# A change to a kernel

A Trainium2 kernel in raw Bass. Each change is traced through the code before it is run; then its result is given, and at the end why.

## The inputs

From the reference program:

~~~python
D_MODEL = 1024
BATCH = 1
SEQ = 512
DEPTH = 1
DEC_BATCH = 8
DEC_SEQ = 8
PAST_LEN = 2048
PAGE_SIZE = 128
A_HEADS = 4
A_KDIM = 128
A_VDIM = 128
A_WIDTH = A_HEADS * A_KDIM
A_CHUNK = 64
B_HEADS = 8
B_HEAD_DIM = 64
B_WIDTH = B_HEADS * B_HEAD_DIM
MOBA_BLOCK = 256
MOBA_TOPK = 3
MOBA_QBLOCK = 64
ROT_DIM = B_HEAD_DIM // 4
ROPE_THETA = 500000.0
N_GROUPS = 4
EXPERTS_PER_GROUP = 8
N_EXPERTS = N_GROUPS * EXPERTS_PER_GROUP
EXPERT_TOPK = 2
D_EXPERT = D_MODEL // 2
MOE_ROWS = 128
IN_WIDTH = 4 * A_WIDTH + 3 * B_WIDTH + 2 * D_MODEL
NORM_EPS = 1e-6
kernel_name = 'hybrid_hgrn2_moba_hmoe_step'
F32 = jnp.float32
_drawn_inputs = setup_inputs
def setup_inputs(seed: int = 0) -> dict:
    key = jax.random.key(seed)
    ks = jax.random.split(key, 32)
    n_pages = PAST_LEN // PAGE_SIZE
    n_pool = (DEC_BATCH * n_pages * 5) // 4
    nrm = lambda k, shape, s: jax.random.normal(k, shape, jnp.float32) * s
    return {
        'x_prompt': nrm(ks[0], (BATCH, SEQ, D_MODEL), 1.0),
        'x_sample': nrm(ks[1], (DEC_BATCH, DEC_SEQ, D_MODEL), 1.0),
        'c_prompt': nrm(ks[2], (BATCH, D_MODEL), 1.0),
        'c_sample': nrm(ks[3], (DEC_BATCH, D_MODEL), 1.0),
        'cache_k': nrm(ks[4], (DEPTH, n_pool, B_HEADS, PAGE_SIZE, B_HEAD_DIM), 1.0),
        'cache_v': nrm(ks[5], (DEPTH, n_pool, B_HEADS, PAGE_SIZE, B_HEAD_DIM), 1.0),
        'state_hgrn': nrm(ks[6], (DEPTH, DEC_BATCH, A_HEADS, A_KDIM, A_VDIM), 0.3),
        'page_table': jax.random.permutation(ks[7], n_pool)[:DEC_BATCH * n_pages]
                      .reshape(DEC_BATCH, n_pages).astype(jnp.int32),
        'w_ada': nrm(ks[8], (DEPTH, D_MODEL, 6 * D_MODEL), D_MODEL ** -0.5),
        'b_ada': nrm(ks[9], (DEPTH, 6 * D_MODEL), 0.01),
        'norm_mix': 1.0 + nrm(ks[10], (DEPTH, D_MODEL), 0.02),
        'norm_ffn': 1.0 + nrm(ks[11], (DEPTH, D_MODEL), 0.02),
        'w_in': nrm(ks[12], (DEPTH, D_MODEL, IN_WIDTH), D_MODEL ** -0.5),
        'hgrn_lb_logits': nrm(ks[13], (DEPTH + 1, A_WIDTH), 0.5),
        'hgrn_norm': 1.0 + nrm(ks[14], (DEPTH, A_VDIM), 0.02),
        'w_proj_a': nrm(ks[15], (DEPTH, A_WIDTH, D_MODEL), A_WIDTH ** -0.5),
        'w_proj_b': nrm(ks[16], (DEPTH, B_WIDTH, D_MODEL), B_WIDTH ** -0.5),
        'w_out': nrm(ks[17], (DEPTH, D_MODEL, D_MODEL), D_MODEL ** -0.5),
        'w_group': nrm(ks[18], (DEPTH, D_MODEL, N_GROUPS), D_MODEL ** -0.5),
        'b_group': nrm(ks[19], (DEPTH, N_GROUPS), 0.01),
        'w_expert_router': nrm(ks[20], (DEPTH, N_GROUPS, D_MODEL, EXPERTS_PER_GROUP), D_MODEL ** -0.5),
        'b_expert_router': nrm(ks[21], (DEPTH, N_GROUPS, EXPERTS_PER_GROUP), 0.01),
        'w_gate': nrm(ks[22], (DEPTH, N_EXPERTS, D_MODEL, D_EXPERT), D_MODEL ** -0.5),
        'w_up': nrm(ks[23], (DEPTH, N_EXPERTS, D_MODEL, D_EXPERT), D_MODEL ** -0.5),
        'w_down': nrm(ks[24], (DEPTH, N_EXPERTS, D_EXPERT, D_MODEL), D_EXPERT ** -0.5),
        'norm_final': 1.0 + nrm(ks[25], (D_MODEL,), 0.02),
    }
def setup_inputs(seed=0):
    import zlib
    import numpy as np
    out = dict(_drawn_inputs(seed))
    spreads = {}
    factors = {'b_expert_router': 7.419, 'norm_final': 21.558, 'hgrn_norm': 2.896, 'b_group': 3.455}
    for name, (base, spread) in spreads.items():
        noise = np.random.default_rng([zlib.crc32(name.encode()), seed]).standard_normal(out[name].shape)
        drawn = base * np.exp(spread * noise) if base else spread * noise
        out[name] = __import__('jax').numpy.asarray(drawn.astype(out[name].dtype))
    for name, factor in factors.items():
        out[name] = (out[name] * factor).astype(out[name].dtype)
    return out
~~~

## The kernel

This version passes the check below. Parts that the changes do not touch are left out, as marked.

~~~python
from contextlib import ExitStack
import concourse.bass as bass
from concourse import mybir
F32 = mybir.dt.float32
I32 = mybir.dt.int32
ALU = mybir.AluOpType
ACT = mybir.ActivationFunctionType
AX = mybir.AxisListType.X
P = 128
D = 1024
KD = D // P
SEQ = 512
# ... lines 13 to 16 left out
PT_ = SEQ // P
NT = PT_ + 1
NCOND = 1 + NSEQ
AH = 4
BH = 8
DH = 64
# ... lines 23 to 31 left out
ROWS = 32
PASSES = CAP // ROWS
# ... lines 34 to 45 left out
LEVELS = (64, 32, 16, 8, 4, 2, 1)
NL = len(LEVELS)
CONST = {}
# ... lines 49 to 59 left out
def part(t, at, *dims):
    n = 1
    for d in dims:
        n *= d
    v = t[:, at:at + n]
    if len(dims) == 1:
        return v
    names = "abcde"[:len(dims)]
    return v.rearrange("p (" + " ".join(names) + ") -> p " + " ".join(names), **dict(zip(names, dims)))
def bass_hybrid_step(nc, x_prompt, x_sample, c_prompt, c_sample, cache_k, cache_v, state_hgrn, page_table,
# ... lines 70 to 74 left out
    with ExitStack() as ctx:
        def sb(name, cols, dt=F32):
            return ctx.enter_context(nc.sbuf_tensor(name, [P, cols], dt))
        def sem(name):
            return ctx.enter_context(nc.semaphore(name))
        ps = [ctx.enter_context(nc.psum_tensor(f"bank{i}", [P, 512], F32)) for i in range(8)]
        arena = sb("arena", 6 * CHUNK + 4608 + 5120 + 17408)
        ringA = 0
        SC = 4 * CHUNK
        HT = 6 * CHUNK
        XR = HT + 4608
        QF = XR + 5120
        AG = QF + 4608
        BQ = AG + 5120
        ring = [part(arena, ringA + s * CHUNK, CHUNK) for s in range(6)]
        hT = part(arena, HT, KD, T)
        xr = part(arena, XR, NT, D)
# ... lines 92 to 96 left out
        bq, bk, bv = bqkv
# ... lines 98 to 103 left out
        attnT = part(arena, XR, AH, T)
        logf = part(arena, XR + 2304, AH, T)
        kdT = part(arena, XR + 2304, AH, NT, 128)
        oa = part(arena, SC, NT, 512)
        stP = part(arena, SC + 2560, AH, 128)
        st0 = [part(arena, SC + 3072 + 1024 * i, NSEQ, 128) for i in range(2)]
        st1 = [part(arena, SC + 5120 + 1024 * i, NSEQ, 128) for i in range(2)]
        vbd = [part(arena, SC + 7168, NSEQ, 128), part(arena, QF + 2304 + 1152, NSEQ, 128)]
        qbd = [part(arena, QF + 2304 + 576 * i, NSEQ, 72) for i in range(2)]
        qbd64 = [part(arena, QF + 2304 + 576 * i, NSEQ, NSMP) for i in range(2)]
# ... lines 114 to 119 stand in the diff
        ob = part(arena, SC + 2048, NT, 512)
        qz = part(arena, BQ, NSEQ, BH, 32)
        keyT = [part(arena, XR + 1024 + 2048 * n, 4, 512) for n in range(2)]
        snew = [part(arena, SC + 7680 + 64 * i, 64) for i in range(2)]
        pnewT = part(arena, SC + 7936, 128)
        gseq = [part(arena, SC + 4352, KD, NSMP), part(arena, BQ + 720, KD, NSMP)]
        S = [part(arena, SC + a, 4, 4, P) for a in (4608, 2048)]
        accS = part(arena, SC + 6656, 4, 4, DH)
        PT = part(arena, SC, 4, 2 * BH, 4, TS)
        gated = part(arena, AG, KD, T)
        pa_w = part(arena, BQ + 2560, 4, D)
        ga_w = [[part(arena, at, 4, P) for at in two] for two in ((XR, XR + 512), (BQ + 2048, BQ + 6656))]
# ... lines 132 to 138 left out
        hs = [part(arena, BQ + 128 * q, 2, 2 * ROWS) for q in range(PASSES)]
# ... lines 140 to 145 left out
        C = {}
        for n, (a, k) in CONST.items():
            if a < KEPT:
                C[n] = cst[:, a:a + k]
            elif a < ATTN[1]:
                C[n] = part(arena, AG + 4608 + a - ATTN[0], k)
            elif a < ROUTE[1]:
                C[n] = part(arena, ROUTER + 324 + a - ROUTE[0], k)
        ident, ones, before = C["ident"], C["ones"], C["before"]
# ... lines 155 to 170 left out
        mx = sb("mx", 40)
        sm = sb("sm", 40)
        amx = part(arena, XR + 4480, 40)
# ... lines 174 to 186 left out
        def S_(*names):
            return [sem(n) for n in names]
        c_in, xin, lvl_in, wr_in, attn_in = S_(
# ... lines 190 to 200 left out
        for what, slot in zip(plan, slots):
            filled[slot] += 128 if what[0] in ("k", "v") else 16
            where[what] = (slot, filled[slot], taken[slot])
            loads.append((what, *where[what]))
            taken[slot] += 1
# ... lines 206 to 212 stand in the diff
                                                "kd_copied")
        o_mm, s_mm, s_up, o_ev = S_("o_done", "state_product", "state_ready", "o_copied")
        vb_r, so_mm, sn_mm, sn_r, so_t = S_(
            "v_and_q_blocked", "so_done", "new_state_product",
            "new_state_ready", "so_copied")
        hs_r, hq_r, oa_r, oat_mm, oat_r = S_("o_squares", "o_std", "oa_ready", "oa_transposed", "oaT_ready")
        rope_r, qkt_mm, qkt_r = S_("rope_ready", "qk_transposed", "qkT_ready")
        sc_mm, mx_r, ex_r, pt_mm, pt_r, pv_mm, ob_r = S_("scores_done", "max_ready", "probs_ready", "probs_transposed",
                                                       "probsT_ready", "pv_done", "ob_rows")
        key_mm, keyA, keyD, ss_ev = S_("keys_transposed", "keysT_a", "keysT_b", "sscores_copied")
        nw_mm, sb_r, sp_r, pn_r, sT_mm, sTA, sTD, nT_mm, nT_r = S_(
            "new_scores", "sbias_ready", "sprobs_ready", "sprobs_normed", "sprobs_turned", "sprobsT_a", "sprobsT_b",
            "newprobs_turned", "newprobsT_ready")
        spv, accA, accD, of_mm, ot_r = S_("spv_done", "outputs_copied_a", "outputs_copied_b", "ofold_done", "ob_sample_ready")
        obt_mm, obt_r = S_("ob_transposed", "obT_ready")
        g_mm, g_r, pr_mm, mg_r, bc_mm, bc_r, y_mm, x2_r, xin2 = S_(
            "gates_done", "gates_ready", "branch_done", "merged_ready", "gatebc_done", "gatebc_ready", "y_done",
            "x2_ready", "x_again")
        h2b_mm, h2b_r, h2_out, lg_mm = S_("h2_turned", "h2_rows_ready", "h2_stored", "logits_and_ranks_done")
        rt_a, rt_b, oh_r, tb_mm, tb_r = S_("route_max", "route_exp",
                                                      "onehot_ready", "table_done", "table_ready")
        lt_r = sem("turned_logits_copied")
        g_cl, xt2, xtA, xtD, sl, hd, yA = S_(
# ... lines 236 to 239 left out
        gu_ev, hid_mm = S_("gate_up_copied", "gate_up_turned")
# ... lines 241 to 244 left out
        kv_out, g2_mm, g2_r = S_("kv_stored", "gate2_done", "gate2_ready")
        nrm = sem("norm_scale")
        yin = [sem(f"y_in{t}") for t in range(NT)]
        fin_w, fin_a, fin_s, fin_v = S_("choices_summed", "final_sums_and_last_rows", "final_std_and_scaled_rows", "final_prompt_rows")
        epsv = sm[:, 0:1]
        rows_out = sem("final_rows_stored")
        sn_t, clamped = S_("snew_ready", "page_numbers_clamped")
        pa_in, ga_mm, ga_s, pa_mm, pa_d = S_(
            "proj_a_in", "gate_a_done", "gate_a_sigmoid", "branch_a_done", "branch_a_gated")
        ga_in = [sem(f"gate_a_weights{i}") for i in range(2)]
        h_a, mod_r = S_("hT_prompt_ready", "modulation_and_f_ready")
        ada_cp, ada_t = S_("mod_rows_copied", "mod_turned")
        qdup_r, gseq_r, y_r = S_("sample_queries_spread", "gates_spread", "y_taken")
        qks = sem("sample_scores_done")
        sbias, ssum, soff, bm8, rank8 = (blk[:, a:a + 9] for a in (0, 9, 18, 36, 45))
        bs16 = [mx[:, 16 * i:16 * i + 16] for i in range(2)]
        bs8 = mx[:, 32:40]
# ... lines 262 to 264 left out
        bmp = sm[:, 8:24]
        gt8, eq8 = (part(arena, SC + 7808 + a, 8, 8) for a in (0, 64))
        ybuf = [part(arena, 2 * D * t, 2 * D) for t in range(NT)]
        fgain = part(arena, XR, D)
        weight_of = [part(arena, XR + D + P * c, P) for c in range(2 * NT)]
# ... lines 270 to 281 left out
            return part(arena, rt_at[0] - n, *dims)
        lg = rt(NT, 36)
        rexp = rt(NT, 5)
        def unit_of(v):
            return v // NL * (NL + 1) + v % NL + 1
# ... lines 287 to 295 stand in the diff
                in_units += [(c, x[:, m, cols]) for cols in HALVES]
        for c, x in ((4, bq), (5, bk), (2, ai), (3, ag), (6, bv)):
            in_units += [(c, x[0:(P if t < PT_ else NSMP), t, :]) for t in range(NT)]
        in_bank = [u % 4 + (4 if u >= 16 else 0) for u in range(len(in_units))]
        EARLY, PRODUCTS = 19, AH * (NL + 1)
# ... lines 301 to 303 left out
        def load_pages(eng, what):
# ... lines 305 to 307 left out
            vals = ring[slot].rearrange("p (n h c) -> p n h c", n=2, h=BH)
# ... lines 309 to 329 left out
        def _(sp):
# ... lines 331 to 349 left out
            for what, slot, f, n in loads[2:]:
# ... lines 351 to 360 left out
                if what[0] == "ada":
                    src = weights(w_ada[0][:, what[1] * 512:(what[1] + 1) * 512])
                    sp.dma_start(slot_view(slot, 8, 512), src).then_inc(fill[slot], 16)
                elif what[0] == "in":
                    src = weights(w_in[0][:, what[1] * 512:(what[1] + 1) * 512])
                    sp.dma_start(slot_view(slot, 8, 512), src).then_inc(fill[slot], 16)
# ... lines 367 to 370 left out
                elif what[0] == "pb":
                    src = weights(w_proj_b[0])
                    sp.dma_start(slot_view(slot, 4, D), src).then_inc(fill[slot], 16)
                elif what[0] == "out":
                    src = weights(w_out[0][:, what[1] * 512:(what[1] + 1) * 512])
                    sp.dma_start(slot_view(slot, 8, 512), src).then_inc(fill[slot], 16)
# ... lines 377 to 396 left out
            sp.dma_start(fgain, norm_final.unsqueeze(0).to_broadcast([P, D])).then_inc(c_in, 16)
# ... lines 398 to 420 left out
        def _(g):
            g.wait_ge(h_r, KD + 1)
            g.wait_ge(h_a, KD + 1)
            cos = C["cos"].rearrange("p (t f) -> p t f", f=8)
            sin = C["sin"].rearrange("p (t f) -> p t f", f=8)
            def rotate(x, t):
                r, gtt = rows(t), g.tensor_tensor
                x3 = x[0:r, t, :].rearrange("p (h c) -> p h c", c=DH)
                x1, x2 = x3[:, :, 0:8], x3[:, :, 8:16]
                cb = cos[0:r, t, :].unsqueeze(1).to_broadcast([r, BH, 8])
                sb_ = sin[0:r, t, :].unsqueeze(1).to_broadcast([r, BH, 8])
# ... lines 432 to 441 left out
            for v in range(AH * NL):
                h, n = v // NL, LEVELS[v % NL]
                cols = T if n <= 4 else SEQ
# ... lines 445 to 447 left out
                g.tensor_tensor(kdec[v % 2][:, 0:cols], af[:, h, 0:cols], diff[v % 2][:, 0:cols], ALU.mult)\
                    .then_inc(kd_r, 1)
                x = v - (AH * NL - 2 * NT)
                if x >= 0:
                    g.wait_ge(in_ev, 16 + 2 * NT)
# ... lines 453 to 461 left out
                        .then_inc(sn_out2[(h - 1) % 2], 16)
                    if h + 1 < AH:
                        g.wait_ge(so_mm, h)
                        g.dma_start(st0[(h + 1) % 2], state_hgrn[0, :, h + 1].rearrange("n k v -> k n v"))\
                            .then_inc(s0_in2[(h + 1) % 2], 16)
# ... lines 467 to 472 stand in the diff
            g.wait_ge(rope_r, 2)
            for t in range(PT_):
                for dst, x in ((k_prompt, bk), (v_prompt, bv)):
                    g.dma_start(dst[0, 0, :, t * P:(t + 1) * P, :].rearrange("h t d -> t h d"),
                                x[:, t, :].rearrange("p (h d) -> p h d", d=DH)).then_inc(kv_out, 16)
            for n in range(NSEQ):
                for dst, x in ((k_sample, bk), (v_sample, bv)):
                    g.dma_start(dst[0, n].rearrange("h t d -> t h d"),
                                x[8 * n:8 * n + 8, PT_, :].rearrange("p (h d) -> p h d", d=DH)).then_inc(kv_out, 16)
# ... lines 482 to 546 left out
        def _(act):
# ... lines 548 to 551 left out
            def square(x, t):
                act.activation(part(arena, SC, D)[0:rows(t), :], x[0:rows(t), t, :], ACT.Square,
                               accum_out=ssq[0:rows(t), t:t + 1]).then_inc(ssq_r, 1)
# ... lines 555 to 561 left out
            for k in range(KD):
                act.wait_ge(xt_r, k + 1)
                act.activation(hT[:, k, 0:SEQ], ps[2 + k % 2][:, :], ACT.Copy).then_inc(h_a, 1)
            act.wait_ge(mod_r, 1)
            act.drain()
            for k in range(4):
                ins = act.activation(hT[:, k, 0:SEQ], hT[:, k, 0:SEQ], ACT.Identity, scale=A1[:, k * NCOND:k * NCOND + 1],
                                     bias=m3[:, k, 0:1])
            ins.then_inc(h_a, 1)
            def take_projected(u):
                c, dst = in_units[u]
                act.wait_ge(in_mm, u + 1)
                rr, cc = dst.shape[0], dst.shape[1]
                fn = {0: ACT.Silu, 1: ACT.Sigmoid, 3: ACT.Silu}.get(c, ACT.Copy)
                if rr == NSMP:
                    for j in range(2):
                        ins = act.activation(dst[:, 256 * j:256 * j + 256], ps[in_bank[u]][64 * j:64 * j + rr, 0:256], fn)
                    ins.then_inc(in_ev, 1)
                else:
                    act.activation(dst, ps[in_bank[u]][0:rr, 0:cc], fn).then_inc(in_ev, 1)
            def decay(w):
                if w < PRODUCTS and w % (NL + 1):
                    v = w // (NL + 1) * NL + w % (NL + 1) - 1
                    cols = T if LEVELS[v % NL] <= 4 else SEQ
# ... lines 586 to 589 left out
                    act.activation(d, d, ACT.Exp, scale=-1.0).then_inc(e_r, 1)
# ... lines 591 to 598 left out
            for w in range(PRODUCTS):
# ... lines 600 to 603 left out
                if w % (NL + 1) == 0:
                    act.activation(logf[:, h, :], bsum[:, h, :], ACT.Exp).then_inc(eb_r, 1)
                if h and w % (NL + 1) == 3 or w == PRODUCTS - 1:
                    last_of = AH - 1 if w == PRODUCTS - 1 else h - 1
                    act.wait_ge(dl_r, last_of + 1)
                    act.activation(bsum[:, last_of, :], bsum[:, last_of, :], ACT.Exp).then_inc(el_r, 1)
            for h in range(AH):
                act.wait_ge(kt_mm, h + 1)
                act.activation(kdT[:, h, 0:PT_, :], ps[4 + h % 2][:, :].rearrange("p (t k) -> p t k", k=P), ACT.Copy)
                act.activation(kdT[0:NSMP, h, PT_, :], ps[6 + h % 2][0:NSMP, 0:P], ACT.Copy).then_inc(kt_ev, 1)
            def head_squares(r, t, heads):
                for h in heads:
                    act.activation(kdT[0:r, h, t % PT_, :], oa[0:r, t, h * P:(h + 1) * P], ACT.Square,
                                   accum_out=hss[0:r, t * AH + h:t * AH + h + 1])
                    act.drain()
            for c in range(PT_):
                act.wait_ge(o_mm, c + 1)
                act.activation(oa[:, c, :], ps[c % 2][:, :], ACT.Copy).then_inc(o_ev, 1)
# ... lines 622 to 626 left out
            def sample_rows(h):
                act.wait_ge(so_mm, h + 1)
                act.activation(oa[0:NSMP, PT_, h * P:(h + 1) * P], ps[4 + h % 2][0:NSMP, 0:P], ACT.Copy).then_inc(so_t, 1)
                act.drain()
                head_squares(NSMP, PT_, (h,))
            def take_oa(t):
                act.wait_ge(oat_mm, t + 1)
                r = rows(t)
                act.activation(oaT[:, :, t * P:t * P + r], ps[6 + t % 2][:, 0:4 * r].rearrange("p (k t) -> p k t", t=r),
                               ACT.Copy, scale=colv[:, 72:73]).then_inc(oat_r, 1)
# ... lines 637 to 641 left out
            sample_rows(3)
            act.drain().then_inc(hs_r, 1)
            act.wait_ge(hq_r, 3)
            act.activation(hss[:, PT_ * AH:], hss[:, PT_ * AH:], ACT.Sqrt).then_inc(hq_r, 1)
            take_oa(PT_)
# ... lines 647 to 662 stand in the diff
                act.activation(obT[:, :, t * P:(t + 1) * P], ps[4 + t % 2][:, :].rearrange("p (k t) -> p k t", t=P),
                               ACT.Copy).then_inc(obt_r, 1)
            for par in range(2):
                act.wait_ge(sn_out2[par], 32)
            def take_keys(s_, n):
                for hp in range(2):
# ... lines 669 to 671 left out
                    act.activation(keyT[n][:, hp], ps[hp][:, :], ACT.Copy).then_inc(keyA, 1)
# ... lines 673 to 677 left out
            def take_scores(p, c):
                act.wait_ge(qks, 4 * p + c + 1)
                for k in range(2):
                    for a in range(2):
                        at = 8 * a + 2 * c + k
                        act.activation(S[p % 2][:, c, a::2].rearrange("p r (i b g) -> p b g r i", b=2, g=2)[:, k],
                                       ps[4 + 2 * a + c % 2][:, 0:256].rearrange("p (b g r i) -> p b g r i", r=2, b=2, g=2)[:, k],
                                       ACT.Copy,
                                       accum_out=bs16[p % 2][:, at:at + 1])
                    act.drain().then_inc(ss_ev, 1)
            def exps(p, b0, b1):
                if b0 == 0:
                    act.wait_ge(sb_r, p + 1)
                for b in range(b0, b1):
                    act.activation(block_of(p, b), block_of(p, b), ACT.Exp, bias=sbias[:, b:b + 1], scale=0.125,
                                   accum_out=ssum[:, b:b + 1])
                    act.drain()
                if b1 == NBLK:
                    act.activation(snew[p % 2], snew[p % 2], ACT.Exp, bias=sbias[:, 8:9], scale=0.125,
                                   accum_out=ssum[:, 8:9])
                    act.drain().then_inc(sp_r, 1)
            for kind, p in SAMPLE_PHASES:
# ... lines 700 to 710 left out
                else:
# ... lines 712 to 714 left out
                    act.activation(pnewT[0:64, :], ps[5][0:64, 0:P], ACT.Copy).then_inc(nT_r, 1)
                    for c in (0, 2):
                        act.wait_ge(sT_mm, 4 * p + c + 1)
                        act.activation(PT[:, c].rearrange("p e r t -> p r e t"), ps[c][:, :].rearrange("p (r e t) -> p r e t", r=4, t=TS),
                                       ACT.Copy).then_inc(sTA, 1)
# ... lines 720 to 737 left out
            def gate_rows(dst, mm, done):
                for q in range(4):
                    act.wait_ge(mm, q + 1)
                    k, r = q % 2, (P, NSMP)[q // 2]
                    act.activation(dst[q // 2][0:r, 512 * k:512 * k + 512], ps[q][0:r, :], ACT.Copy).then_inc(done, 1)
# ... lines 743 to 749 left out
            def modulate_tile(t):
                A3 = A2[:, :].rearrange("p (k n) -> p k n", n=NCOND)
                act.wait_ge(xt_r, KD + t + 1)
                for k in range(4, KD):
                    ins = act.activation(hT[:, k, t * P:(t + 1) * P], ps[3][:, (k - 4) * P:(k - 3) * P], ACT.Identity,
                                         scale=A3[:, k, 0:1], bias=m3[:, 24 + k, 0:1])
                ins.then_inc(h_a, 1)
            def take_logits(t):
                act.wait_ge(lg_mm, t + 1)
                act.activation(logT[0:36, t * P:t * P + rows(t)], ps[7][0:36, 0:rows(t)], ACT.Copy).then_inc(lt_r, 1)
            def take_h2(t):
                for k in range(2):
                    act.wait_ge(h2b_mm, 2 * t + k + 1)
                    act.activation(xr[0:rows(t), t, 512 * k:512 * k + 512], ps[k][0:rows(t), :], ACT.Copy).then_inc(h2b_r, 1)
# ... lines 764 to 776 left out
            act.activation(rexp, rexp, ACT.Exp).then_inc(rt_b, 1)
# ... lines 778 to 782 left out
            def act_job(j, par, nxt, done=None):
                n = j * PASSES
                def silu(q):
# ... lines 786 to 788 left out
                    act.activation(hs[q], turned_gu(q)[:, :, 0:2 * ROWS], ACT.Silu).then_inc(sl, 1)
                def take_y(q):
# ... lines 791 to 793 left out
                    act.activation(yj[par][q], ps[6 + q % 2][:, 0:256], ACT.Copy).then_inc(yA, 1)
# ... lines 795 to 814 left out
            for t in range(NT):
                act.wait_ge(fin_a, t + 1)
                act.activation(fsq[0:rows(t), :], ybuf[t][0:rows(t), 0:D], ACT.Square,
                               accum_out=fss[0:rows(t), t:t + 1])
                act.drain()
                act.activation(fss[0:rows(t), t:t + 1], fss[0:rows(t), t:t + 1], ACT.Sqrt, scale=1.0 / D,
                               bias=epsv[0:rows(t)]).then_inc(fin_s, 1)
                if t:
                    act.wait_ge(nrm, 3 + t)
                    x = ybuf[t - 1][:, 0:D]
                    act.activation(x, x, ACT.Copy, scale=fss[:, t - 1:t]).then_inc(fin_s, 1)
        @block.tensor
        def _(pe):
            MM, TR = pe.matmul, pe.transpose
# ... lines 829 to 869 left out
            def project(u):
# ... lines 871 to 876 left out
                if u >= 4:
                    pe.wait_ge(in_ev, u - 3)
                for k in range(KD):
                    if c < 2:
                        m, cols = v // 2, HALVES[v % 2]
# ... lines 882 to 890 left out
                ins.then_inc(in_mm, 1)
                if v == (7 if c < 2 else NT - 1):
                    pe.wait_ge(in_mm, u + 1)
# ... lines 894 to 904 left out
            pe.wait_ge(in_ev, 16)
# ... lines 906 to 925 left out
            pe.wait_ge(in_ev, len(in_units))
            for h in range(AH):
# ... lines 928 to 932 left out
                TR(ps[6 + h % 2][0:NSMP, 0:P], af[:, h, SEQ:T], ident).then_inc(kt_mm, 1)
# ... lines 934 to 953 left out
            def sample_state(h):
# ... lines 955 to 962 left out
                MM(o, attnT[0:NSMP, h, SEQ:T], ai[0:NSMP, PT_, h * P:(h + 1) * P], start=True, stop=False)
                for n in range(NSEQ):
                    ins = MM(o, qbd64[h % 2][:, n, :], st0[h % 2][:, n, :], start=False, stop=(n == NSEQ - 1))
                ins.then_inc(so_mm, 1)
                for k in range(2):
                    ins = MM(ps[2 - 2 * (h % 2) + k][:, :], kdT[0:NSMP, h, PT_, :], vbd[h % 2][0:NSMP, 4 * k:4 * k + 4, :].rearrange("p n v -> p (n v)"),
# ... lines 969 to 988 left out
            for t in range(NT):
                r = rows(t)
                for x, bank, done in ((bq, ps[2 + t % 2], qkt_r), (bk, ps[t % 2], kT_r)):
                    if t >= 2:
                        pe.wait_ge(done, t - 1)
                    for k in range(4):
                        ins = TR(bank[:, k * r:(k + 1) * r], x[0:r, t, k * P:(k + 1) * P], ident[0:r, 0:r])
                    ins.then_inc(qkt_mm, 1)
# ... lines 997 to 1033 stand in the diff
            for t in range(PT_):
                if t >= 2:
                    pe.wait_ge(obt_r, t - 1)
                for k in range(4):
                    ins = TR(ps[4 + t % 2][:, k * P:(k + 1) * P], ob[:, t, k * P:(k + 1) * P], ident)
                ins.then_inc(obt_mm, 1)
# ... lines 1040 to 1042 left out
            def fold_outputs(bank):
# ... lines 1044 to 1047 left out
                sel = C["select"].rearrange("p (r a c) -> p r a c", r=4, a=2)
                for e in range(4):
                    for r in range(4):
                        for par in range(2):
                            ins = MM(bank[64 * par:64 * par + 64, 16 * e:16 * e + 16], accS[:, e, r, :], sel[:, r, par, :],
# ... lines 1053 to 1057 left out
            def gate_a(u):
                m, cols, c = u // 2, HALVES[u % 2], u % 4
# ... lines 1060 to 1066 left out
                for k in range(KD):
                    ins = MM(ps[2 * (c % 2)][:, 0:T // 2], ga_w[m % 2][k // 4][:, k % 4, :], hT[:, k, cols],
                             start=(k == 0), stop=(k == KD - 1))
                ins.then_inc(ga_mm, 1)
                for k in range(4):
                    ins = MM(ps[2 * (c % 2) + 1][:, 0:T // 2], pa_w[:, k, m * P:(m + 1) * P], oaT[:, k, cols],
# ... lines 1073 to 1092 left out
            def score(p, c):
# ... lines 1094 to 1106 left out
                for h4 in range(4):
                    for a in range(2):
                        for n in range(2):
                            for hh in range(2):
                                h, r0, rr = 4 * hh + h4, 32 * (2 * n + hh), slice(64 * a, 64 * a + 64)
# ... lines 1112 to 1115 left out
            def key_phase(p):
# ... lines 1117 to 1123 left out
                for h4 in range(4):
                    for n in range(2):
                        for hh in range(2):
                            h, r0 = 4 * hh + h4, 32 * (2 * n + hh)
                            rr = slice(64 * (h % 2), 64 * (h % 2) + 64)
# ... lines 1129 to 1379 left out
        def _(v):
            TT, TSC, STT, CP = v.tensor_tensor, v.tensor_scalar, v.scalar_tensor_tensor, v.tensor_copy
            RED = v.tensor_reduce
# ... lines 1383 to 1392 left out
            CP(cT[:, :, 0:NCOND], ps[1][:, 0:KD * NCOND].rearrange("p (k n) -> p k n", n=NCOND)).then_inc(cT_r, 1)
            v.wait_ge(silu_c, 2)
            TSC(omlb, lb[:, 0:4], -1.0, 1.0, ALU.mult, ALU.add)
            def norm_rows(x, dst):
                v.wait_ge(ssq_r, NT)
                TSC(ssq[:, 0:NT], ssq[:, 0:NT], 1.0 / D, EPS, ALU.mult, ALU.add).then_inc(nrm, 1)
# ... lines 1399 to 1401 left out
                for t in range(NT):
                    r = rows(t)
                    TSC(dst[0:r, t, :], x[0:r, t, :], rstd[0:r, t:t + 1], None, ALU.mult).then_inc(xn_r, 1)
            def take_mod(c):
# ... lines 1406 to 1409 left out
                CP(arow[c % 2], ps[6 + c % 2][:, 0:P]).then_inc(ada_cp, 1)
# ... lines 1411 to 1422 left out
            for k in range(KD):
                v.wait_ge(xt_r, k + 1)
                CP(hT[:, k, SEQ:T], ps[4 + k % 2][:, 0:NSMP]).then_inc(h_r, 1)
# ... lines 1426 to 1436 left out
            TT(tail, tail, m3[:, 0:KD, 1:NCOND].unsqueeze(3).to_broadcast([P, KD, NSEQ, TS]), ALU.add).then_inc(h_r, 1)
# ... lines 1438 to 1443 left out
            v.wait_ge(in_ev, 16)
# ... lines 1445 to 1447 left out
            TSC(af, logf, -1.0, 1.0, ALU.mult, ALU.add).then_inc(mod_r, 1)
            v.wait_ge(lvl_in, 48)
            TSC(pages[0:1, :], pages[0:1, :], 0, cache_k.shape[1] - 1, ALU.max, ALU.min).then_inc(clamped, 1)
# ... lines 1451 to 1454 left out
            def difference(x):
                h, n = x // NL, LEVELS[x % NL]
                cols = T if n <= 4 else SEQ
# ... lines 1458 to 1460 left out
                TT(diff[x % 2][:, 0:cols].rearrange("p (j c) -> p j c", c=2 * n), b,
                   b[:, :, n - 1:n].to_broadcast([P, cols // (2 * n), 2 * n]), ALU.subtract).then_inc(d_r, 1)
            def accumulate(w):
# ... lines 1464 to 1469 left out
                src = ps[w % 2][:, :].rearrange("p (t c) -> p t c", c=P)
# ... lines 1471 to 1502 left out
            for x in range(AH * NL):
# ... lines 1504 to 1509 left out
                cols = T if n <= 4 else SEQ
                TT(qdec[x % 2][:, 0:cols], aq[:, h, 0:cols], diff[x % 2][:, 0:cols], ALU.mult).then_inc(qd_r, 1)
# ... lines 1512 to 1521 left out
            def block(h):
# ... lines 1523 to 1526 left out
                CP(qbd[h % 2][:, :, 0:TS], aq[:, h, SEQ:T].rearrange("p (n t) -> p n t", t=TS)).then_inc(vb_r, 1)
# ... lines 1528 to 1530 left out
            for c in range(PT_):
# ... lines 1532 to 1534 left out
                for h in range(AH):
# ... lines 1536 to 1538 left out
                    else:
                        ins = CP(stP[:, h, :], new)
# ... lines 1541 to 1543 left out
            def new_state(h):
# ... lines 1545 to 1547 left out
                TT(st1[h % 2], st0[h % 2], e3[:, h, PT_:12].unsqueeze(2).to_broadcast([P, NSEQ, P]), ALU.mult)
# ... lines 1549 to 1554 left out
            def head_rows(tiles, step):
                cols = slice(AH * tiles[0], AH * (tiles[-1] + 1))
                v.wait_ge(hs_r, step)
                TSC(hss[:, cols], hss[:, cols], 1.0 / P, EPS, ALU.mult, ALU.add).then_inc(hq_r, 1)
                v.wait_ge(hq_r, 2 * step)
                v.reciprocal(hss[:, cols], hss[:, cols])
                v.drain()
                for t in tiles:
                    for h in range(AH):
                        r, cols = rows(t), slice(h * P, (h + 1) * P)
                        STT(oa[0:r, t, cols], oa[0:r, t, cols], hss[0:r, t * AH + h:t * AH + h + 1], ag[0:r, t, cols],
                            ALU.mult, ALU.mult)
                v.drain().then_inc(oa_r, 1)
            v.wait_ge(in_ev, 16 + 4 * NT)
# ... lines 1569 to 1576 left out
            new_state(3)
            v.wait_ge(so_t, AH)
            head_rows((PT_,), 2)
            for t in range(NT):
                r = rows(t)
# ... lines 1582 to 1612 stand in the diff
                        v.wait_ge(kv_out, 16)
                    TT(ob[:, i, :].rearrange("p (h c) -> p h c", c=DH), ps[4 + i % 2][:, :].rearrange("p (h c) -> p h c", c=DH),
                       amx[:, 32:40].unsqueeze(2).to_broadcast([P, BH, DH]), ALU.mult).then_inc(ob_r, 1)
                    v.drain()
            v.wait_ge(qkt_r, NT)
# ... lines 1618 to 1620 left out
            for half in range(2):
                for h in range(BH):
                    src, dst = slice(64 * (h % 2), 64 * (h % 2) + 64), slice(64 * half, 64 * half + 64)
                    CP(qz[dst, :, h, 8 * (h % 4):8 * (h % 4) + TS], qT[src, h // 2, SEQ:T].rearrange("p (n t) -> p n t", t=TS))
# ... lines 1625 to 1630 left out
            def take_new(p):
# ... lines 1632 to 1635 left out
                TT(snew[p % 2], ps[4][:, 0:64], C["newmask"][:, m0:m0 + 64], ALU.add)
# ... lines 1637 to 1639 left out
            def choose_blocks(p, step):
                sn, bs = snew[p % 2], bs8
                if step == 0:
                    v.wait_ge(ss_ev, NBLK * (p + 1))
                    RED(nm1, sn, AX, ALU.max)
                    TT(bs8, bs16[p % 2][:, 0:8], bs16[p % 2][:, 8:16], ALU.add)
                    RED(bmr.rearrange("p (y g) -> p y g", g=4), S[p % 2].rearrange("p c r (i g) -> p (c r) g i", g=4), AX, ALU.max)
                    v.drain()
                    RED(bmp.rearrange("p (c g) -> p c g", g=4), bmr.rearrange("p (c r g) -> p c g r", r=4, g=4), AX, ALU.max)
                    v.drain()
                    RED(bm8[:, 0:8], bmp.rearrange("p (b g) -> p b g", g=2), AX, ALU.max)
                    v.drain()
                if step == 1:
                    bj = bs.unsqueeze(1).to_broadcast([P, 8, 8])
                    bi = bs.unsqueeze(2).to_broadcast([P, 8, 8])
# ... lines 1655 to 1673 left out
                    TSC(sbias[:, 0:8], soff[:, 0:8], sbias[:, 8:9], None, ALU.add).then_inc(sb_r, 1)
# ... lines 1675 to 1689 left out
            for kind, p in SAMPLE_PHASES:
                if kind == "k":
                    for c in range(4):
                        s_ = 4 * p + c
                        for n in range(2):
                            for hp in (2, 3):
# ... lines 1696 to 1702 left out
                                CP(keyT[n][:, hp], ps[hp][:, :]).then_inc(keyD, 1)
# ... lines 1704 to 1710 left out
                else:
                    for c in (1, 3):
# ... lines 1713 to 1715 left out
                        CP(PT[:, c].rearrange("p e r t -> p r e t"), ps[c][:, :].rearrange("p (r e t) -> p r e t", r=4, t=TS)).then_inc(sTD, 1)
# ... lines 1717 to 1729 left out
                    CP(accS[:, 2:4], ps[7][:, :].rearrange("p (e r d) -> p e r d", e=2, r=4)).then_inc(accD, 1)
# ... lines 1731 to 1747 left out
            def norm_tile(t):
# ... lines 1749 to 1752 left out
                TSC(xr[0:r, t, :], res[0:r, t, :], rstd[0:r, t:t + 1], None, ALU.mult).then_inc(xn_r, 1)
# ... lines 1754 to 1764 left out
            def take_out(t, k):
                u, r, gt = 2 * t + k, rows(t), gate1[0 if t < PT_ else 1]
                bank = ps[(4, 5, 6)[u % 3]]
                cols = slice(512 * k, 512 * k + 512)
                v.wait_ge(y_mm, u + 1)
                if t < PT_:
                    TT(res[:, t, cols], bank[:, :], gt[:, cols], ALU.mult).then_inc(y_r, 1)
# ... lines 1772 to 1787 left out
            for t in range(PT_):
# ... lines 1789 to 1794 left out
                add_input(t, slice(0, D)).then_inc(x2_r, 1)
# ... lines 1796 to 1799 left out
            add_input(PT_, slice(512, D)).then_inc(x2_r, 1)
# ... lines 1801 to 1807 left out
            TT(tail, tail, m3[:, 24:24 + KD, 1:NCOND].unsqueeze(3).to_broadcast([P, KD, NSEQ, TS]), ALU.add).then_inc(h_r, 1)
# ... lines 1809 to 1906 left out
            for c in range(2 * NT):
                k, t = c // NT, c % NT
                TSC(job1[c], C["iota"], jb[:, k, t:t + 1], pay[:, k, t:t + 1], ALU.is_equal, ALU.mult).then_inc(oh_r, 1)
# ... lines 1910 to 1912 left out
            for q in range(PASSES):
                rr = slice(ROWS * q, ROWS * q + ROWS)
# ... lines 1915 to 1948 left out
            def dve_rows(j, par):
                v.wait_ge(xt2, j + 1)
                CP(xgT[par][:, 4:8, :], ps[1][:, 0:4 * CAP].rearrange("p (k s) -> p k s", s=CAP)).then_inc(xtD, 1)
            def dve_job(j, par, nxt, done=None):
                n = j * PASSES
                def take_gate_up(q):
# ... lines 1955 to 1957 left out
                    CP(gu[q], ps[2 + q % 2][:, 0:256]).then_inc(gu_ev, 1)
                def multiply(q):
# ... lines 1960 to 1962 left out
                    TT(hid[q], hs[q], turned_gu(q)[:, :, 2 * ROWS:4 * ROWS], ALU.mult).then_inc(hd, 1)
# ... lines 1964 to 1980 left out
            def sum_row(t):
                r, y0, gt, pair = rows(t), ybuf[t][0:rows(t), 0:D], gate2[0 if t < PT_ else 1], 2 + 2 * (t % 3)
                for half in range(2):
                    cols = slice(512 * half, 512 * half + 512)
# ... lines 1985 to 2000 left out
def shape_constants():
    import numpy as np
    c = np.zeros((P, NCONST), np.float32)
    def put(name, a):
        at, n = CONST[name]
# ... lines 2006 to 2064 left out
~~~

## The check

Each version is built for the chip and then run in the instruction-level simulator with its race detector on. The run must end, and the outputs must be finite and agree with the reference within bounds. A version can fail by a data race, a semaphore race, a deadlock, NaN or inf, wrong values, a read of memory that it has not written, or a refusal by the build. The simulator fills memory that was never written with NaN and refuses most reads of bytes that still belong to an earlier tile.

## Change 1, to the kernel above

~~~diff
--- before.py
+++ after.py
@@ -114,6 +114,7 @@
         oaT = part(arena, QF, AH, T)
         obT = part(arena, QF + 2304, AH, T)
         qT = part(arena, AG, 4, T)
+        qT_odd = part(arena, XR + 1024, 4, SEQ)
         kT = part(arena, AG + 2304, 4, T)
         prob = [part(arena, SC + 512 * i, 512) for i in range(2)]
         probT = [part(arena, SC + 1024 + 512 * i, 512) for i in range(2)]
@@ -206,7 +207,7 @@
         fill0, used0 = filled, taken
         cT_t, cT_r, silu_c = S_("vectors_and_cond_transposed", "cond_ready", "silu_c_lb_and_log_f")
         ssq_r, std_r, xn_r, xt_r, h_r = S_("row_squares", "row_std", "rows_normed", "rows_transposed", "hT_ready")
-        in_mm, in_ev, kT_r = S_("in_proj_done", "in_proj_copied", "kT_ready")
+        in_mm, in_ev, kT_r, zeroed = S_("in_proj_done", "in_proj_copied", "kT_ready", "tails_zeroed")
         d_r, e_r, qd_r, kd_r, at_mm, at_ac = S_("diff_ready", "decay_ready", "q_decayed", "k_decayed",
                                               "attn_done", "attn_added")
         eb_r, dl_r, el_r, qk_r, kt_mm, kt_ev = S_("exp_b", "diff_last", "exp_last", "qk_ready", "kd_transposed",
@@ -287,9 +288,6 @@
         def turned_gu(q):
             return ps[4 + q % 2][:, 0:256].rearrange("p (c s) -> p c s", c=2)
         HALVES = (slice(0, T // 2), slice(T // 2, T))
-        groups = [(0, (0, 2, 4, 6)), (0, (1, 3, 5, 7)), (1, (0, 2)), (1, (1, 3)), (1, (4, 6)), (1, (5, 7))]
-        groups += [(i, (h,)) for i in (2, 3) for h in range(BH)]
-        first = [sum(len(hs) for _i, hs in groups[:g]) for g in range(len(groups) + 1)]
         in_units = []
         for c, x in ((0, aq), (1, af)):
             for m in range(4):
@@ -467,6 +465,10 @@
             g.wait_ge(s_up, PT_)
             g.dma_start(s_prompt[0, 0].rearrange("h k v -> k h v"), stP).then_inc(kv_out, 16)
             g.wait_ge(oa_r, 2)
+            g.memset(qT[64:128, :, 0:SEQ], 0.0).then_inc(zeroed, 1)
+            g.drain()
+            g.memset(qT_odd[0:64], 0.0).then_inc(zeroed, 1)
+            g.drain()
             g.dma_start(arena[:, AG + 4608:AG + 4608 + ATTN[1] - ATTN[0]], consts[:, ATTN[0]:ATTN[1]]).then_inc(attn_in, 16)
             g.wait_ge(ob_r, PT_)
             g.wait_ge(in_ev, 41)
@@ -647,16 +649,19 @@
             for t in range(NT):
                 r = rows(t)
                 act.wait_ge(qkt_mm, 2 * t + 1)
-                act.activation(qT[:, :, t * P:t * P + r], ps[2 + t % 2][:, 0:4 * r].rearrange("p (k t) -> p k t", t=r),
-                               ACT.Copy).then_inc(qkt_r, 1)
-            for g, (i, heads) in enumerate(groups):
-                n = (i + 1) * P
-                act.wait_ge(mx_r, g + 1)
-                if g >= 2:
-                    act.wait_ge(pt_mm, g - 1)
-                for j, h in enumerate(heads):
-                    act.activation(prob[g % 2][:, j * n:(j + 1) * n], ps[g % 2][:, j * n:(j + 1) * n], ACT.Exp,
-                                   bias=mx[:, first[g] + j:first[g] + j + 1], scale=0.125, accum_out=sm[:, BH * i + h:BH * i + h + 1])
+                cols, src = slice(t * P, t * P + r), ps[2 + t % 2][:, 0:4 * r].rearrange("p (k t) -> p k t", t=r)
+                if t < PT_:
+                    act.activation(qT[0:64, :, cols], src[0:64], ACT.Copy)
+                    act.activation(qT_odd[64:128, :, cols], src[64:128], ACT.Copy).then_inc(qkt_r, 1)
+                else:
+                    act.activation(qT[:, :, cols], src, ACT.Copy).then_inc(qkt_r, 1)
+            for u in range(PT_ * BH):
+                i = u // BH
+                act.wait_ge(mx_r, u + 1)
+                if u >= 2:
+                    act.wait_ge(pt_mm, u - 1)
+                act.activation(prob[u % 2][:, 0:(i + 1) * P], ps[u % 2][:, 0:(i + 1) * P], ACT.Exp,
+                               bias=mx[:, u:u + 1], scale=0.125, accum_out=sm[:, u:u + 1])
                 act.drain().then_inc(ex_r, 1)
             for t in range(PT_):
                 act.wait_ge(obt_mm, t + 1)
@@ -997,37 +1002,32 @@
             pe.wait_ge(qkt_r, NT)
             pe.wait_ge(kT_r, NT)
             pe.wait_ge(oat_r, NT)
-            NU = len(groups)
+            pe.wait_ge(zeroed, 2)
+            NU = PT_ * BH
             for s_ in range(NU + 2):
                 if s_ < NU:
-                    i, heads = groups[s_]
-                    n = (i + 1) * P
+                    i, h = s_ // BH, s_ % BH
                     if s_ >= 2:
                         pe.wait_ge(ex_r, s_ - 1)
-                    for j, h in enumerate(heads):
-                        rr = slice(64 * (h % 2), 64 * (h % 2) + 64)
-                        ins = MM(ps[s_ % 2][:, j * n:(j + 1) * n], qT[rr, h // 2, i * P:(i + 1) * P],
-                                 kT[rr, h // 2, 0:n], start=True, stop=True)
-                    ins.then_inc(sc_mm, 1)
+                    MM(ps[s_ % 2][:, 0:(i + 1) * P], (qT, qT_odd)[h % 2][:, h // 2, i * P:(i + 1) * P],
+                       kT[:, h // 2, 0:(i + 1) * P], start=True, stop=True).then_inc(sc_mm, 1)
                 if 1 <= s_ <= NU:
                     u = s_ - 1
                     pe.wait_ge(ex_r, u + 1)
                     if u >= 2:
                         pe.wait_ge(pt_r, u - 1)
-                    for k in range(len(groups[u][1]) * (groups[u][0] + 1)):
+                    for k in range(u // BH + 1):
                         ins = TR(ps[2 + u % 2][:, k * P:(k + 1) * P], prob[u % 2][:, k * P:(k + 1) * P], ident)
                     ins.then_inc(pt_mm, 1)
                 if s_ >= 2:
                     u = s_ - 2
-                    i, heads = groups[u]
+                    i, h = u // BH, u % BH
                     pe.wait_ge(pt_r, u + 1)
-                    if i >= 2 and heads[0] == 0:
+                    if h == 0 and i >= 2:
                         pe.wait_ge(ob_r, i - 1)
-                    for j, h in enumerate(heads):
-                        for k in range(i + 1):
-                            at = (j * (i + 1) + k) * P
-                            ins = MM(ps[4 + i % 2][:, h * DH:(h + 1) * DH], probT[u % 2][:, at:at + P],
-                                     bv[:, k, h * DH:(h + 1) * DH], start=(k == 0), stop=(k == i))
+                    for k in range(i + 1):
+                        ins = MM(ps[4 + i % 2][:, h * DH:(h + 1) * DH], probT[u % 2][:, k * P:(k + 1) * P],
+                                 bv[:, k, h * DH:(h + 1) * DH], start=(k == 0), stop=(k == i))
                     ins.then_inc(pv_mm, 1)
             pe.wait_ge(ob_r, PT_)
             pe.wait_ge(attn_in, 16)
@@ -1582,31 +1582,27 @@
                 v.wait_ge(qkt_mm, 2 * t + 2)
                 CP(kT[:, :, t * P:t * P + r], ps[t % 2][:, 0:4 * r].rearrange("p (k t) -> p k t", t=r)).then_inc(kT_r, 1)
             v.wait_ge(attn_in, 16)
-            NU = len(groups)
-            for s_ in range(NU + 2):
+            NU = PT_ * BH
+            for s_ in range(NU + 3):
                 if s_ < NU:
-                    i, heads = groups[s_]
-                    n, w = (i + 1) * P, len(heads)
-                    u = slice(first[s_], first[s_ + 1])
+                    i = s_ // BH
                     v.wait_ge(sc_mm, s_ + 1)
-                    all_ = ps[s_ % 2][:, 0:w * n].rearrange("p (h c) -> p h c", c=n)
-                    own = all_[:, :, i * P:n]
-                    TT(own, own, C["causal"].unsqueeze(1).to_broadcast([P, w, P]), ALU.add)
+                    own = ps[s_ % 2][:, i * P:(i + 1) * P]
+                    TT(own, own, C["causal"], ALU.add)
                     v.drain()
-                    RED(amx[:, u], all_, AX, ALU.max)
+                    RED(amx[:, s_:s_ + 1], ps[s_ % 2][:, 0:(i + 1) * P], AX, ALU.max)
                     v.drain()
-                    TSC(mx[:, u], amx[:, u], -0.125, None, ALU.mult).then_inc(mx_r, 1)
+                    TSC(mx[:, s_:s_ + 1], amx[:, s_:s_ + 1], -0.125, None, ALU.mult).then_inc(mx_r, 1)
                 if 1 <= s_ <= NU:
-                    g = s_ - 1
-                    v.wait_ge(pt_mm, g + 1)
-                    if g >= 2:
-                        v.wait_ge(pv_mm, g - 1)
-                    n = (groups[g][0] + 1) * P * len(groups[g][1])
-                    CP(probT[g % 2][:, 0:n], ps[2 + g % 2][:, 0:n]).then_inc(pt_r, 1)
-                g = s_ - 2
-                if g >= 0 and (g + 1 == NU or groups[g + 1][0] > groups[g][0]):
-                    i = groups[g][0]
-                    v.wait_ge(pv_mm, g + 1)
+                    u = s_ - 1
+                    v.wait_ge(pt_mm, u + 1)
+                    if u >= 2:
+                        v.wait_ge(pv_mm, u - 1)
+                    n = (u // BH + 1) * P
+                    CP(probT[u % 2][:, 0:n], ps[2 + u % 2][:, 0:n]).then_inc(pt_r, 1)
+                if s_ >= 2 and (s_ - 2) % BH == BH - 1:
+                    i = (s_ - 2) // BH
+                    v.wait_ge(pv_mm, BH * (i + 1))
                     v.reciprocal(amx[:, 32:40], sm[:, BH * i:BH * (i + 1)])
                     v.drain()
                     if i == 0:
~~~

### Trace

1. Hunks in order.
 - Views: adds `qT_odd = part(arena, XR + 1024, 4, SEQ)`, words XR+1024 to XR+3072.
 - Semaphores: adds `zeroed`.
 - Deletes `groups` and `first`.
 - GpSimd: two memsets, on `qT[64:128, :, 0:SEQ]` and `qT_odd[0:64]`, between `wait_ge(oa_r, 2)` and the `attn_in` DMA.
 - ScalarE: query copies split by partition half; exps run per head (32 units) on banks 0/1, `prob`, `mx`, `sm`.
 - TensorE: waits `zeroed` 2; one 128-row score matmul per head; transposes to banks 2/3; products to banks 4/5.
 - VectorE: per-head mask, max, scale; `probT` copy; ob scaling once per eight units, loop `NU + 3`.

2. Arithmetic of the new operands. T is 576 (512 + 64). Even head: `(qT, qT_odd)[0]` has queries in rows 0..63 and zeros in 64..127 over columns 0..511. The product with `kT[:, h // 2, ...]` keeps rows 0..63 only, which is head 2k. Odd head: `qT_odd` has rows 0..63 zero and `src[64:128]` above, giving head 2k+1. Zero times kT is 0 only if kT is finite. VectorE writes all 128 rows by `CP(kT[:, :, t * P:t * P + r], ...)` and TensorE waits `kT_r, NT`. Every word has a writer: qT rows 0..63 ScalarE, rows 64..127 GpSimd, and the reverse in `qT_odd`. The score columns i*128..i*128+127 stay below 512, inside both.

3. Does any sample reader still find full queries? `CP(qz[dst, ...], qT[src, h // 2, SEQ:T]` takes columns 512..575. These come from the else branch, `act.activation(qT[:, :, cols], src, ACT.Copy)`, over all partitions, and the memset stops at SEQ. The two writers touch disjoint bytes, so no mutual order is needed.

4. Is XR+1024..XR+3072 free at the memset? The latest earlier owners are `attnT` (XR to XR+2304) and `kdT` (XR+2304 to XR+4864), which replaced logf.
 - attnT's last printed read is sample_state(3), ending in `so_mm` 4. ScalarE waits on it in sample_rows(3) and gives `so_t` 4; VectorE waits `so_t, AH` before head_rows and `oa_r` 2.
 - kdT: sample head squares write slot 0 of each head, h=1 landing at 2944..3072, inside the new view. They precede `act.drain().then_inc(hs_r, 1)`, which head_rows step 2 awaits.
 - TensorE's state product reads kdT slot PT_. Head 0's lies at 2816..2944, inside. Head 3's lies at 4736, outside. Head 0's read precedes so_mm 4 in the in-order matmul stream.
 - Prompt state products are behind `s_up, PT_`, waited by GpSimd itself.
 GpSimd sits behind `g.wait_ge(oa_r, 2)`, which closes the region.

5. Does ScalarE's write to `qT_odd[64:128]` have the same cover? It follows take_oa(PT_), waiting `oat_mm` 5. The transpose of the sample oa rows can only follow the sample oa_r; that PE wait is in left-out lines. Independently, ScalarE itself waits `hq_r, 3`, which VectorE raises after `so_t` 4, so attnT and its own kdT writes are finished.

6. Who else uses the region afterwards? `keyT[0]` is exactly XR+1024..XR+3072. ScalarE writes it after its `obt_mm` waits; obt follows all score matmuls on TensorE. VectorE's hp 2,3 copies come after the key-phase transposes, later on TensorE. `ga_w[0]` ends at XR+1024 and `amx` starts at XR+4480, so neither touches it.

7. Is the qT memset safe over the older tenant of AG? Gates `ag` are read by head_rows, ended by `v.drain().then_inc(oa_r, 1)`. `ai` is read by the so matmuls (so_mm 4), prompt products and VectorE's `block`, already ordered. The exact ag/ai offsets are left out, but all these readers finish before oa_r 2.

8. `zeroed`: two increments, one wait for 2, so no other combination satisfies it. The second memset carries its own completion increment. GpSimd core order does not matter between the two memsets, since they write disjoint bytes with a `g.drain()` between them. The delayed attn_in DMA follows drains and is needed by VectorE, whose oa_r 2 is already given, so no cycle appears. One extra semaphore: the total is not fully printed.

9. `qkt_r`: for t<4 two activations, the increment on the second; ScalarE is a strict FIFO, so the first precedes it. Count is NT=5, matching both waits. TensorE reuses bank 2+t%2 after `wait_ge(done, t - 1)`: at t=2 it wants 1, given after both t=0 copies.

10. Pipeline, first trips. PE s_=0: score to bank 0, sc_mm 1. VectorE masks, drains, reduces, drains, mx_r 1. ScalarE exp, ex_r 1. PE s_=1: score to bank 1, waits ex_r 1, transposes to bank 2, pt_mm 1. VectorE s_=1: mx_r 2, then pt_mm 1, probT[0], pt_r 1. PE s_=2: ex_r 1 frees bank 0; transposes u=1 after ex_r 2; product u=0 after pt_r 1. VectorE's bank accesses end before mx_r, so ScalarE's exp does not collide with them.

11. Middle trip, s_=9. PE: ex_r 8, score; u=8 waits ex_r 9 and pt_r 7, transposes one block plus another (i=1); product u=7 waits pt_r 8, given at VectorE s_=8. VectorE s_=9: sc_mm 10, mx_r 10, pt_mm 9, pv_mm 7, copy, then (9-2)%8=7: i=0, pv_mm 8, reachable. It reads bank 4 while unit 8 writes bank 5. Unit 16 returns to bank 4 behind `ob_r` 1. In the i==0 branch kv_out 16 comes from stP's DMA alone, since the later ones follow `ob_r, PT_`.

12. Buffers: prob[u%2] rewritten after pt_mm u-1, i.e. transpose u-2 done. probT[u%2] rewritten after pv_mm u-1. Largest width is 4*128=512, one bank and one prob slot. The product groups are sequential and complete before the next start, on distinct 64-column ranges; the Trainium skill's PSUM page says start clears bits, not data, so finished heads survive.

13. Last trips. VectorE s_=32 copies u=31, pt_r 32; PE s_=33 makes pv_mm 32; VectorE s_=33: 31%8=7, i=3. s_=34 does nothing. `sm[:, u]` with u=8i+h matches `sm[:, BH*i:BH*(i+1)]`; mx and amx use 32 of 40 columns.

14. Operand rules: memset and ScalarE halves start at 0 or 64 with 64 rows; mask add has one PSUM and one SBUF input; GpSimd touches only SBUF. Whether left-out lines still name `groups` cannot be seen.

15. Weighing: no printed line yields a fault. The riskiest access is the GpSimd memset of `qT_odd[0:64]` over attnT and kdT, closed by `g.wait_ge(oa_r, 2)`, and on the reader's side by `pe.wait_ge(zeroed, 2)`. The forecast is a pass, with left-out uses of the old names the main residue.

Verdict before the run: it passes the check (chance of passing: 91 in 100).

### Result

The version passed the check.

## Why change 1 passed

A near version failed with a data race:

~~~text
RaceCondition: Single-core race (core 0)
READ(arena) without proper synchronization with prior op WRITE(arena) which is Pool instruction #103, but this READ is only synchronized with Pool instructions through #93.
Prior Instruction I-2340 :  PL Memset wait:S[oa_ready]>=2 out=[dt.float32@arena_set+3348480:[[51712, 64], [576, 4], [1, 512]]] mode=Const constant=0  update:S[tails_zeroed]++1
[cut]
~~~

From that version to this one:

~~~diff
--- before.py
+++ after.py
@@ -1003,4 +1003,5 @@
             pe.wait_ge(kT_r, NT)
             pe.wait_ge(oat_r, NT)
+            pe.wait_ge(zeroed, 2)
             NU = PT_ * BH
             for s_ in range(NU + 2):
~~~

The change makes each score matmul read all 128 rows, for example `(qT, qT_odd)[h % 2][:, h // 2, i * P:(i + 1) * P]`. Half of those rows are zeros written by GpSimd, an engine whose work the waits on `qkt_r`, `kT_r` and `oat_r` do not cover. The code keeps this right with `pe.wait_ge(zeroed, 2)`: each memset adds 1, so 2 needs both.

The near version lacks only that wait. Its message names the prior write as a Pool Memset after `S[oa_ready]>=2`, 64 partitions with pattern `[576, 4], [1, 512]`, updating `tails_zeroed`. That is `g.memset(qT[64:128, :, 0:SEQ], 0.0)`. The message does not name the reader; it is likely the unit 0 score, which reads `qT` for head 0.

By the printed waits, units 0 and 1 are the exposed ones. VectorE waits `attn_in`, whose DMA GpSimd issues after both memsets and drains, so from unit 2 on `pe.wait_ge(ex_r, s_ - 1)` carries that order to TensorE. The first two scores are issued before it.

The rule comes from the message and from the architecture page of the Trainium skill: engines run in parallel and are ordered only through semaphores. The region's earlier tenants are held off by `g.wait_ge(oa_r, 2)`.

The trace in hindsight. One remark in step 13 is false: `amx` uses all 40 columns, 32 for the maxima and `amx[:, 32:40]` for the reciprocals. The two ranges are disjoint, so the verdict does not change. Step 8 with step 15 decided it: two increments, one wait for 2, and `pe.wait_ge(zeroed, 2)` named as the reader's guard, which is exactly the line the near version lacks. The trace did not say that only units 0 and 1 depend on it. Steps 5 and 7 leaned in part on left-out lines (the PE wait for the sample oa rows, the `ag` and `ai` offsets). Step 8 could not total the semaphores and step 14 could not see left-out uses of `groups`. The pass settles those two for the build, and in the simulator the order over the old tenants; it settles nothing about the chip.

To carry over. When a matmul's contraction is widened over rows that another engine zero-fills, check that TensorE waits for every fill before its first such read, since waits reached through later pipeline stages leave the first trips uncovered.
